# A change to a kernel

A Trainium2 kernel in Tile for eight cores. Each change is traced through the code before it is run; then its result is given, and at the end why.

## The inputs

From the reference program:

~~~python
D_MODEL = 2048
BATCH = 1
SEQ = 256
DEPTH = 1
RET_QK_DIM = 128
RET_V_DIM = 256
RET_HEADS = D_MODEL // RET_V_DIM
RET_QK_WIDTH = RET_HEADS * RET_QK_DIM
RET_WIDTH = RET_HEADS * RET_V_DIM
CHUNK = 128
DIFF_HEAD_DIM = 128
DIFF_V_DIM = 2 * DIFF_HEAD_DIM
DIFF_HEADS = D_MODEL // DIFF_V_DIM
DIFF_QK_WIDTH = DIFF_HEADS * 2 * DIFF_HEAD_DIM
DIFF_WIDTH = DIFF_HEADS * DIFF_V_DIM
Q_BLOCK = 128
ROPE_THETA = 10000.0
NORM_EPS = 1e-6
SUBLN_EPS = 1e-5
SPLIT_SIZES = (RET_QK_WIDTH, RET_QK_WIDTH, RET_WIDTH, RET_WIDTH,
               DIFF_QK_WIDTH, DIFF_QK_WIDTH, DIFF_WIDTH, DIFF_WIDTH,
               D_MODEL, D_MODEL)
SPLIT_POINTS = tuple(int(v) for v in np.cumsum(SPLIT_SIZES)[:-1])
IN_WIDTH = int(sum(SPLIT_SIZES))
kernel_name = 'hybrid_retention_diffattn_gated_block'
_drawn_inputs = setup_float32
def setup_float32(seed: int = 0) -> dict:
    key = jax.random.key(0)
    ks = jax.random.split(key, 12)
    f32 = jnp.float32
    x = jax.random.normal(ks[0], (BATCH, SEQ, D_MODEL), f32)
    norm_w = 1.0 + 0.02 * jax.random.normal(ks[1], (DEPTH, D_MODEL), f32)
    w_in = jax.random.normal(ks[2], (DEPTH, D_MODEL, IN_WIDTH), f32) * D_MODEL ** -0.5
    w_ret_up = jax.random.normal(ks[3], (DEPTH, RET_WIDTH, D_MODEL), f32) * RET_WIDTH ** -0.5
    w_diff_up = jax.random.normal(ks[4], (DEPTH, DIFF_WIDTH, D_MODEL), f32) * DIFF_WIDTH ** -0.5
    w_out = jax.random.normal(ks[5], (DEPTH, D_MODEL, D_MODEL), f32) * D_MODEL ** -0.5
    lambda_q1 = 0.1 * jax.random.normal(ks[6], (DEPTH, DIFF_HEAD_DIM), f32)
    lambda_k1 = 0.1 * jax.random.normal(ks[7], (DEPTH, DIFF_HEAD_DIM), f32)
    lambda_q2 = 0.1 * jax.random.normal(ks[8], (DEPTH, DIFF_HEAD_DIM), f32)
    lambda_k2 = 0.1 * jax.random.normal(ks[9], (DEPTH, DIFF_HEAD_DIM), f32)
    subln_w = 1.0 + 0.02 * jax.random.normal(ks[10], (DEPTH, DIFF_V_DIM), f32)
    final_norm_w = 1.0 + 0.02 * jax.random.normal(ks[11], (D_MODEL,), f32)
    return {'x': x, 'norm_w': norm_w, 'w_in': w_in, 'w_ret_up': w_ret_up,
            'w_diff_up': w_diff_up, 'w_out': w_out, 'lambda_q1': lambda_q1,
            'lambda_k1': lambda_k1, 'lambda_q2': lambda_q2, 'lambda_k2': lambda_k2,
            'subln_w': subln_w, 'final_norm_w': final_norm_w}
def setup_float32(seed=0):
    import zlib
    import numpy as np
    out = dict(_drawn_inputs(seed))
    spreads = {}
    factors = {'norm_w': 3.48,
     'lambda_q1': 30.988,
     'lambda_q2': 4.15,
     'lambda_k2': 5.648,
     'subln_w': 22.432,
     'final_norm_w': 8.457,
     'lambda_k1': 2.671}
    for name, (base, spread) in spreads.items():
        noise = np.random.default_rng([zlib.crc32(name.encode()), seed]).standard_normal(out[name].shape)
        drawn = base * np.exp(spread * noise) if base else spread * noise
        out[name] = jnp.asarray(drawn.astype(out[name].dtype))
    for name, factor in factors.items():
        out[name] = (out[name] * factor).astype(out[name].dtype)
    return out
def setup_inputs():
    return {k: jnp.asarray(v).astype(jnp.bfloat16) for k, v in setup_float32(0).items()}
~~~

## The kernel

This version passes the check below.

~~~python
import contextlib
import math
import numpy as np
import concourse.bass as bass
import concourse.tile as tile
from concourse import masks, mybir
from concourse.replica_groups import get_cc_xor_peer_info
F32 = mybir.dt.float32
BF16 = mybir.dt.bfloat16
F16 = mybir.dt.float16
ALU = mybir.AluOpType
ACT = mybir.ActivationFunctionType
AX = mybir.AxisListType
D = 2048
S = 256
P = 128
KT = 16
R8 = ("core_a", "core_b", "hbm")
GROUPS = [list(range(8))]
def input_shard_spec():
    return {
        "w_ret_up": (None, None, R8),
        "w_diff_up": (None, None, R8),
        "w_out": (None, None, R8),
    }
def _tables():
    pos = np.arange(S, dtype=np.float64)
    ret_f = np.exp(-math.log(10000.0) * np.linspace(0.0, 1.0, 64))
    rope_f = 10000.0 ** (-np.arange(0, 128, 2) / 128.0)
    tabs = np.zeros((64, 4, S), np.float32)
    for i, f in enumerate((ret_f, rope_f)):
        ang = (pos[:, None] * f[None, :]).T
        tabs[:, 2 * i] = np.cos(ang)
        tabs[:, 2 * i + 1] = np.sin(ang)
    dec = np.zeros((8, P, 256), np.float32)
    k = np.arange(P)[:, None]
    j = np.arange(S)[None, :]
    for h in range(8):
        lg = np.log1p(-np.exp2(-5.0 - h))
        dec[h] = np.where(j >= k, np.exp(lg * np.maximum(j - k, 0)), 0.0)
    return tabs.astype(np.float16), dec.astype(np.float16)
def kernel(tc: tile.TileContext, ins: dict, outs: list) -> None:
    nc = tc.nc
    with (
        tc.tile_pool(name="cst", bufs=1) as cst,
        tc.tile_pool(name="wts", bufs=1) as wts,
        tc.tile_pool(name="act", bufs=1) as act,
        tc.tile_pool(name="ps", bufs=8, space=bass.MemoryType.PSUM) as psp,
        tc.manual_schedule(),
        contextlib.ExitStack() as es,
    ):
        _body(tc, nc, ins, outs, cst, wts, act, psp, es)
def _body(tc, nc, ins, outs, cst, wts, act, psp, es):
    V, A, G, T, SY = nc.vector, nc.scalar, nc.gpsimd, nc.tensor, nc.sync
    tabs_np, dec_np = _tables()
    tabs_d = nc.inline_tensor(tabs_np, name="rot_tabs")
    dec_d = nc.inline_tensor(dec_np, name="decay_tab")
    x = ins["x"].rearrange("o (t p) d -> p (o t) d", p=P)
    w_in = ins["w_in"].rearrange("o (k p) n -> p (o k) n", p=P)
    out = outs[0].rearrange("o (t p) d -> p (o t) d", p=P)
    def bank(name, shape, dt=F32):
        return psp.tile(shape, dt, name=name, tag="bank")
    def f2k(name, shape):
        return act.tile(shape, F32, name=name, tag="f2k", bufs=8)
    zero = cst.tile([P, 512], BF16, name="zero")
    V.memset(zero[:], 0.0)
    ident = cst.tile([P, P], BF16, name="ident")
    masks.make_identity(nc, ident[:])
    xchunks = [(0, 2), (2, 4)]
    xs = {}
    def loadx(i, eng):
        a, b = xchunks[i]
        t = act.tile([P, 2, (b - a) * P], BF16, name=f"x{i}")
        eng.dma_start(out=t[:], in_=x[:, :, a * P:b * P])
        for k in range(a, b):
            xs[k] = (t, k - a)
    wd, wq, wv = {}, {}, {}
    def view(off, n, stride):
        w = n * 8
        j0, dj = off // w, stride // w
        return w_in.rearrange("p k (j c) -> p k j c", c=w)[:, :, j0:j0 + dj + 1:dj, :]
    def dma2(eng, t, src):
        if t.shape[1] == 1 or len(t.shape) == 3:
            eng.dma_start(out=t[:], in_=src)
        else:
            for j in range(2):
                eng.dma_start(out=t[:, :, j, :], in_=src[:, :, j, :])
    def w1_parts(ks, pid, alloc=True):
        a, b = ks
        n = b - a
        h256 = bass.ds(pid * 256, 256)
        qa, qb = {0: (0, 2), 1: (0, 0)}.get(a, ks)
        d = q = v = None
        if alloc:
            d = wts.tile([P, n, 2, 256], BF16, name=f"wd{a}")
            if qb > qa:
                q = wts.tile([P, qb - qa, 256], BF16, name=f"wq{a}")
            v = wts.tile([P, n, 2, 256], BF16, name=f"wv{a}")
            for i in range(n):
                wd[a + i] = (d, i)
                wv[a + i] = (v, i)
            for i in range(qb - qa):
                wq[qa + i] = (q, i)
        return (
            (d, view(6144, 256, 2048)[:, a:b, :, h256]),
            (q, w_in[:, qa:qb, 0:2048][:, :, bass.ds((pid % 2) * 1024 + (pid // 2) * 256, 256)] if qb > qa else None),
            (v, view(2048, 256, 8192)[:, a:b, :, h256]),
        )
    pid_a = A.partition_id()
    pid_v = V.partition_id()
    loadx(0, SY)
    loadx(1, SY)
    nw_raw = cst.tile([KT, P], BF16, name="nw_raw")
    G.dma_start(out=nw_raw[:], in_=ins["norm_w"].rearrange("o (k p) -> (o k) p", p=P))
    pid = SY.partition_id()
    p0, p1 = w1_parts((0, 1), pid_a), w1_parts((1, 2), pid_a)
    q0, q1 = w1_parts((0, 1), pid, False), w1_parts((1, 2), pid, False)
    dma2(A, *p0[0])
    dma2(A, *p1[0])
    x_pair = act.tile([P, 2, 2 * P], BF16, name="x_pair")
    A.dma_start(out=x_pair[:], in_=x[:, :, 512:1024][:, :, bass.ds((pid_a % 2) * 256, 256)])
    dma2(A, *p0[1])
    dma2(SY, p0[2][0], q0[2][1])
    dma2(SY, p1[2][0], q1[2][1])
    c2, c4, c8, c12 = (w1_parts(ks, pid) for ks in ((2, 4), (4, 8), (8, 12), (12, 16)))
    a2 = w1_parts((2, 4), pid_a, False)
    dma2(A, c2[0][0], a2[0][1])
    warm = cst.tile([P, 1], F32, name="warm")
    A.activation(warm[:], zero[:, 0:1], ACT.Exp)
    tabs = cst.tile([64, 4, S], F16, name="tabs")
    for i in (1, 2):
        dma2(SY, *c2[i])
    x_own = act.tile([P, 2, P], BF16, name="x_own")
    SY.dma_start(out=x_own[:], in_=x[:, :, D // 2:][:, :, bass.ds(pid * 128, 128)])
    dma2(SY, *c4[0])
    dma2(SY, *c4[2])
    dma2(SY, *c4[1])
    dma2(SY, *c8[0])
    dma2(SY, *c8[1])
    dma2(SY, *c8[2])
    dma2(SY, *c12[1])
    SY.dma_start(out=tabs[:, 0:2, :], in_=tabs_d[:, 0:2, :])
    dma2(SY, *c12[0])
    SY.dma_start(out=tabs[:, 2:4, :], in_=tabs_d[:, 2:4, :])
    for a in (0, 2):
        dma2(SY, c12[2][0][:, a:a + 2], c12[2][1][:, a:a + 2])
    h256 = bass.ds(pid * 256, 256)
    wz, wg = {}, {}
    xres = cst.tile([P, 2, 256], BF16, name="xres")
    fw = cst.tile([P, 256], BF16, name="fw")
    lam_raw = cst.tile([6, P], BF16, name="lam_raw")
    dec = cst.tile([P, 384], F16, name="dec")
    def load_z(a, n):
        t = wts.tile([P, n, 2, 256], BF16, name=f"wz{a}")
        for i in range(n):
            wz[a + i] = (t, i)
        return t, view(4096, 256, 8192)[:, a:a + n, :, h256]
    dma2(SY, *load_z(0, 4))
    dma2(SY, *load_z(4, 4))
    SY.dma_start(out=dec[:, 0:256], in_=dec_d[bass.ds(pid, 1), :, :].rearrange("o p n -> p (o n)"))
    wu = {}
    def load_up(nm, eng, halves=(0, 8)):
        if nm not in wu:
            wu[nm] = wts.tile([P, KT, 256], BF16, name=nm)
        src = ins[nm].rearrange("o (k p) n -> p (o k) n", p=P)
        for a in halves:
            eng.dma_start(out=wu[nm][:, a:a + 8, :], in_=src[:, a:a + 8, :])
    cmask = cst.tile([P, P], BF16, name="cmask")
    masks.make_causal_mask(nc, cmask[:], mask_val=-1e30)
    ones = cst.tile([P, P], F32, name="ones")
    G.memset(ones[:], 1.0)
    onesb = cst.tile([P, P], BF16, name="onesb")
    G.memset(onesb[:], 1.0)
    mhalf = cst.tile([P, 2], F32, name="mhalf")
    G.memset(mhalf[:], -0.5)
    epsf = cst.tile([P, 1], F32, name="epsf")
    G.memset(epsf[:], 1e-6)
    def rsqrt_cols(name, ss, inv_n, eps):
        m = cst.tile([P, 2], F32, name=name + "_m")
        G.tensor_scalar(m[:], ss[:], inv_n, eps, ALU.mult, ALU.add)
        r = cst.tile([P, 2], F32, name=name)
        G.tensor_tensor(r[:], m[:], mhalf[:], ALU.pow)
        return r
    o_ret = act.tile([P, 8, 2, S], BF16, name="o_ret")
    o_diff = act.tile([P, 8, 2, S], BF16, name="o_diff")
    ms = [[act.tile([P, 8, P], BF16, name=f"m_{hf}{cb}") for cb in range(2)] for hf in range(2)]
    h_all = [act.tile([P, 8, 128], F32, name=f"h_{i}") for i in range(2)]
    ss_all = [act.tile([P, 8, n], F32, name=f"ss_{i}") for i, n in ((0, 2), (1, 3))]
    xg = act.tile([P, 8, P + 4], F32, name="xg")
    xq = act.tile([P, 2, 2, P], F32, name="xq")
    rg = act.tile([P, S], BF16, name="rg")
    shared = [t[:] for t in (xg, xq, rg, o_ret, o_diff, *ms[0], *ms[1], *h_all, *ss_all)]
    cc = es.enter_context(tc.collective(replica_groups=GROUPS, shared_outs=shared, sems=12))
    def gather(i, dst, src, pat, wait=()):
        cc.remote_dma_broadcast_einops(dst[:], src[:], remote_sem=cc.sems[i], repeat=pat)
        if wait is not None:
            got = wait or (dst,)
            cc.wait_inc(cc.sems[i], 16 * len(got), acquire=[t[:] for t in got])
    p_dq = bank("p_dq", [P, 2, S])
    p_dk = bank("p_dk", [P, 2, S])
    p_rqk = bank("p_rqk", [P, 2, S])
    p_v = [bank(f"p_v{rt}", [P, 512]) for rt in range(2)]
    for i in range(4):
        pb = (p_dq, p_dk, p_rqk)[i % 3]
        T.matmul(pb[:].rearrange("p a s -> p (a s)"), zero[:, 0:P], zero[:], start=True, stop=i < 1)
    nwp = bank("nwp", [P, KT], BF16)
    nw = cst.tile([P, KT], F32, name="nw")
    ident2 = cst.tile([P, P], BF16, name="ident2")
    V.tensor_scalar(ident2[:], ident[:], 2.0, None, ALU.mult)
    xT = {}
    pt = {}
    ssp = cst.tile([P, 2, 2], F32, name="ssp")
    def squares(c):
        a, b = xchunks[c]
        for rt in range(2):
            junk = act.tile([P, 512], BF16, name="junk", bufs=2)
            A.activation(junk[:, 0:(b - a) * P], xs[a][0][:, rt, :], ACT.Square, accum_out=ssp[:, rt, c:c + 1])
    def transposes(c):
        a, b = xchunks[c]
        p = bank(f"xt{c}", [P, b - a, S], BF16)
        xt = xs[a][0]
        for i in range(b - a):
            for rt in range(2):
                T.transpose(p[:, i, rt * P:(rt + 1) * P], xt[:, rt, i * P:(i + 1) * P], ident[:])
        if c == 0:
            T.transpose(nwp[:], nw_raw[:], ident[:KT, :KT])
            V.tensor_copy(nw[:], nwp[:])
        for i in range(b - a):
            kt = a + i
            t = act.tile([P, S], BF16, name=f"xT{kt}")
            V.tensor_scalar(t[:], p[:, i, :], nw[:, kt:kt + 1], None, ALU.mult)
            xT[kt] = t
        squares(c)
    xo = act.tile([P, P + 4], F32, name="xo")
    par = pid_v % 2
    def swap(dst, src, si, parity):
        for arm in tc.SwitchCoreId([mybir.EngineType.Pool]):
            peer = get_cc_xor_peer_info(arm.logical, 1, node_id_4=arm.node_id_4)
            at = arm.logical % 2 if parity else slice(None)
            cc.remote_dma(dst[:, at], src[:, at], remote_sem=cc.sems[si], pid=peer.peer_pid,
                          routing_id=peer.peer_routing_id, dma_engine_mask=peer.peer_dma_mask)
        cc.wait_inc(cc.sems[si], 16, acquire=[dst[:]])
    def pair_block():
        p = bank("p_pair", [P, 2, S], BF16)
        for i in range(2):
            for rt in range(2):
                T.transpose(p[:, i, rt * P:(rt + 1) * P], x_pair[:, rt, i * P:(i + 1) * P], ident[:])
        nwq = cst.tile([P, 2], F32, name="nwq")
        V.tensor_copy(nwq[:].unsqueeze(1), nw[:, 4:8].rearrange("p (h k) -> p h k", k=2)[:, bass.ds(par, 1), :])
        for i in range(2):
            V.tensor_scalar(xq[:, bass.ds(par, 1), i, :].bitcast(BF16), p[:, i:i + 1, :], nwq[:, i:i + 1], None, ALU.mult)
        swap(xq, xq, 11, True)
        for i in range(4):
            xT[4 + i] = xq[:, i // 2, i % 2, :].bitcast(BF16)
        for rt in range(2):
            junk = act.tile([P, 512], BF16, name="junk", bufs=2)
            A.activation(junk[:, 0:256], x_pair[:, rt, :], ACT.Square, scale=0.5, accum_out=xo[:, P + 2 + rt:P + 3 + rt])
    def own_block():
        p = bank("p_own", [P, S], BF16)
        for rt in range(2):
            T.transpose(p[:, rt * P:(rt + 1) * P], x_own[:, rt, :], ident[:])
        nwo = cst.tile([P, 1], F32, name="nwo")
        V.tensor_copy(nwo[:], nw[:, 8:][:, bass.ds(pid_v, 1)])
        for rt in range(2):
            junk = act.tile([P, 512], BF16, name="junk", bufs=2)
            A.activation(junk[:, 0:P], x_own[:, rt, :], ACT.Square,
                         accum_out=xo[:, P + rt:P + rt + 1])
        V.tensor_scalar(xo[:, 0:P].bitcast(BF16), p[:, 0:S], nwo[:], None, ALU.mult)
        gather(9, xg, xo, "R p c -> S p R c")
        for i in range(8):
            xT[8 + i] = xg[:, i, 0:P].bitcast(BF16)
    def pass_qk(pb, sel, kts):
        for j in range(2):
            for kt in kts:
                if sel is None:
                    q, i = wq[kt]
                    w = q[:, i, j * P:(j + 1) * P]
                else:
                    d, i = wd[kt]
                    w = d[:, i, sel, j * P:(j + 1) * P]
                T.matmul(pb[:, j, :], w, xT[kt][:], start=False, stop=kt == KT - 1 and j == 1)
    def pass_v(kts, between=None):
        for rt in range(2):
            if rt and between:
                between()
            for kt in kts:
                v, i = wv[kt]
                T.matmul(p_v[rt][:], xT[kt][:, rt * P:(rt + 1) * P], v[:, i, :, :].rearrange("p j c -> p (j c)"),
                         start=kt == 0, stop=kt == KT - 1)
    def pass1(a, b):
        pass_qk(p_dq, 0, range(a, b))
        pass_qk(p_dk, 1, range(a, b))
        pass_qk(p_rqk, None, range(a, b))
        pass_v(range(a, b))
    transposes(0)
    transposes(1)
    pass_qk(p_dq, 0, range(0, 2))
    pass_qk(p_dk, 1, range(0, 2))
    pair_block()
    pass_qk(p_rqk, None, range(0, 2))
    pass_v(range(0, 2))
    pass_qk(p_dq, 0, range(2, 4))
    pass_qk(p_dk, 1, range(2, 4))
    pass_qk(p_rqk, None, range(2, 4))
    pass_v(range(2, 4), own_block)
    pass_qk(p_dq, 0, range(4, 8))
    pass_qk(p_dk, 1, range(4, 8))
    pass_v(range(4, 8))
    pass_qk(p_rqk, None, range(4, 8))
    pass_qk(p_dq, 0, range(8, 12))
    for i, nl in enumerate(("lambda_q1", "lambda_k1", "lambda_q2", "lambda_k2")):
        A.dma_start(out=lam_raw[i:i + 1, :], in_=ins[nl][0:1, :])
    A.dma_start(out=lam_raw[4:6, :], in_=ins["subln_w"].rearrange("o (e p) -> (o e) p", p=P))
    pass_qk(p_dk, 1, range(8, 12))
    ss = cst.tile([P, 2], F32, name="ss")
    ssl = cst.tile([P, 2], F32, name="ssl")
    V.tensor_reduce(ssl[:], ssp[:], AX.X, ALU.add)
    V.tensor_reduce(ss[:], xg[:, :, P:P + 4].rearrange("p r (k t) -> p t r k", k=2), AX.XY, ALU.add)
    V.tensor_tensor(ss[:], ss[:], ssl[:], ALU.add)
    r = rsqrt_cols("r", ss, 1.0 / D, 1e-6)
    rhi = cst.tile([P, 2], BF16, name="rhi")
    V.tensor_copy(rhi[:], r[:])
    rlo = cst.tile([P, 2], F32, name="rlo")
    V.tensor_tensor(rlo[:], r[:], rhi[:], ALU.subtract)
    dgs = act.tile([P, 2, 2, P], BF16, name="dgs")
    for i, src in enumerate((r, rlo)):
        for rt in range(2):
            V.tensor_scalar(dgs[:, i, rt, :], ident[:], src[:, rt:rt + 1], None, ALU.mult)
    hr = cst.tile([P, 2], F32, name="hr")
    V.tensor_scalar(hr[:], r[:], 0.5, None, ALU.mult)
    pass_qk(p_rqk, None, range(8, 12))
    def row_bcast():
        rb_ps = bank("rb_ps", [P, S])
        for i in range(2):
            T.matmul(rb_ps[:], onesb[:], dgs[:, i, :, :].rearrange("p t c -> p (t c)"), start=i == 0, stop=i == 1)
        A.copy(rb[:], rb_ps[:])
        for i, E in ((0, V), (2, G)):
            for q in (0, 64):
                E.tensor_tensor(tabr[q:q + 64, i:i + 2, :], tabs[:, i:i + 2, :],
                                rb[0:64].unsqueeze(1).broadcast_to([64, 2, S]), ALU.mult)
    rb = cst.tile([P, S], F32, name="rb")
    tabr = cst.tile([P, 4, S], F32, name="tabr")
    lp = bank("lp", [P, 6], BF16)
    T.transpose(lp[:], lam_raw[:], ident[:6, :6])
    lt = cst.tile([P, 6], F32, name="lt")
    V.tensor_copy(lt[:], lp[:])
    lj = cst.tile([P, 2], F32, name="lj")
    V.tensor_tensor(lj[:], lt[:, 0:4:2], lt[:, 1:4:2], ALU.mult)
    pass_v(range(8, 12), row_bcast)
    pass_qk(p_rqk, None, range(12, 16))
    ls = bank("ls", [P, 2])
    T.matmul(ls[:], ones[:], lj[:], start=True, stop=True)
    le = cst.tile([P, 2], F32, name="le")
    A.activation(le[:], ls[:], ACT.Exp)
    nlam = cst.tile([P, 1], F32, name="nlam")
    pass_qk(p_dq, 0, range(12, 16))
    pass_qk(p_dk, 1, range(12, 16))
    pass_v(range(12, 14))
    pass_v(range(14, 16))
    def rotary(name, pb, ti, swap):
        cos = tabr[:, ti:ti + 1, :].broadcast_to([P, 2, S])
        sin = tabr[:, ti + 1:ti + 2, :].broadcast_to([P, 2, S])
        t1 = f2k(name + "_t1", [P, 2, S])
        t2 = f2k(name + "_t2", [P, 2, S])
        if swap:
            sw = f2k(name + "_sw", [P, 2, S])
            A.activation(sw[0:64], pb[64:128], ACT.Copy, scale=-1.0)
            A.activation(sw[64:128], pb[0:64], ACT.Copy)
        else:
            V.scalar_tensor_tensor(t2[0:64], pb[64:128], -1.0, sin[64:128], ALU.mult, ALU.mult)
            V.tensor_tensor(t2[64:128], pb[0:64], sin[0:64], ALU.mult)
        V.tensor_tensor(t1[:], pb[:], cos, ALU.mult)
        if swap:
            V.tensor_tensor(t2[:], sw[:], sin, ALU.mult)
        return t1, t2
    def rotated(name, ts, E):
        o = act.tile([P, 2, S], BF16, name=name)
        E.tensor_tensor(o[:], ts[0][:], ts[1][:], ALU.add)
        return o
    p_z = [bank(f"p_z{rt}", [P, 512]) for rt in range(2)]
    def zproj(n0, n1):
        for n in range(n0, n1):
            ha, m = divmod(n, KT)
            rt, i8 = divmod(m, 8)
            kt = ha * 8 + i8
            w, i = wz[kt]
            T.matmul(p_z[rt][:], xT[kt][:, rt * P:(rt + 1) * P], w[:, i, :, :].rearrange("p j c -> p (j c)"),
                     start=kt == 0, stop=kt == KT - 1)
    p_g = {}
    def gproj(n0, n1):
        for n in range(n0, n1):
            b, m = divmod(n, 2 * KT)
            cb, kt = divmod(m, KT)
            if n % (2 * KT) == 0:
                p_g[b] = bank(f"p_g{b}", [P, 2, S])
            w, i = wg[kt]
            T.matmul(p_g[b][:, cb, :], w[:, i, b, cb * P:(cb + 1) * P], xT[kt][:], start=kt == 0, stop=kt == KT - 1)
    if True:
        rt1, rt2 = rotary("rqk", p_rqk, 0, False)
        rsend = act.tile([P, S], BF16, name="rsend")
        rqk = act.tile([P, 2, S], BF16, name="rqk")
        own, other = bass.ds(par, 1), bass.ds(1 - par, 1)
        V.tensor_tensor(rsend[:].unsqueeze(1), rt1[:, other, :], rt2[:, other, :], ALU.add)
        swap(rg, rsend, 10, False)
        t, src = load_z(8, 8)
        V.memset(t[:, 0, 0, 0:1], 0.0)
        V.tensor_tensor(rqk[:, own, :], rt1[:, own, :], rt2[:, own, :], ALU.add)
        dma2(SY, t, src)
        vg = view(14336, 256, 2048)[:, :, :, h256]
        gt = [wts.tile([P, 8, 2, 256], BF16, name=f"wg{a}") for a in (0, 8)]
        for b in range(2):
            for n, t in enumerate(gt):
                SY.dma_start(out=t[:, :, b, :], in_=vg[:, n * 8:n * 8 + 8, b, :])
                for i in range(8):
                    wg[n * 8 + i] = (t, i)
        load_up("w_ret_up", SY)
        load_up("w_diff_up", SY, (0,))
        dq = rotated("dq", rotary("dq", p_dq, 2, True), G)
        G.tensor_copy(dec[:, 256:384], dec[:, 0:128])
        dk = rotated("dk", rotary("dk", p_dk, 2, True), V)
        vv = []
        for rt in range(2):
            t = act.tile([P, 512], BF16, name=f"v{rt}")
            A.activation(t[:], p_v[rt][:], ACT.Copy, scale=r[:, rt:rt + 1])
            vv.append(t)
        V.tensor_copy(rqk[:, other, :], rg[:].unsqueeze(1))
        zproj(0, 7)
        V.tensor_tensor(nlam[:], le[:, 1:2], le[:, 0:1], ALU.subtract)
        V.tensor_scalar(nlam[:], nlam[:], -0.2, None, ALU.add)
        scale = 128.0 ** -0.5
        sds = []
        for qb in range(2):
            n = 128 * (qb + 1)
            sd = bank(f"s_d{qb}", [P, 2, n])
            for c in range(2):
                T.matmul(sd[:, c, :], dq[:, c, qb * P:(qb + 1) * P], dk[:, c, 0:n], start=True, stop=True)
            sds.append(sd)
        s_ret = bank("s_ret", [P, 384])
        T.matmul(s_ret[:, 0:256], rqk[:, 1, 0:128], rqk[:, 0, :], start=True, stop=True)
        T.matmul(s_ret[:, 256:384], rqk[:, 1, 128:256], rqk[:, 0, 128:256], start=True, stop=True)
        attn = act.tile([P, 384], BF16, name="attn")
        soft = []
        for qb in range(2):
            sd = sds[qb]
            n = 128 * (qb + 1)
            V.tensor_tensor(sd[:, :, n - P:n], sd[:, :, n - P:n], cmask[:].unsqueeze(1).broadcast_to([P, 2, P]), ALU.add)
            mx = cst.tile([P, 2], F32, name=f"mx{qb}")
            V.tensor_reduce(mx[:], sd[:], AX.X, ALU.max)
            nb = cst.tile([P, 2], F32, name=f"nb{qb}")
            V.tensor_scalar(nb[:], mx[:], -scale, None, ALU.mult)
            pe = act.tile([P, 2, 128 * (qb + 1)], BF16, name=f"pe{qb}")
            sm = cst.tile([P, 2], F32, name=f"sm{qb}")
            for c in range(2):
                A.activation(pe[:, c, :], sd[:, c, :], ACT.Exp, bias=nb[:, c:c + 1], scale=scale,
                             accum_out=sm[:, c:c + 1])
            soft.append((pe, sm))
        pT_ret = act.tile([P, 384], BF16, name="pT_ret")
        V.scalar_tensor_tensor(pT_ret[:], s_ret[:], scale, dec[:], ALU.mult, ALU.mult)
        zproj(7, 18)
        for qb in range(2):
            n = 128 * (qb + 1)
            pe, sm = soft[qb]
            rc = cst.tile([P, 2], F32, name=f"rc{qb}")
            V.reciprocal(rc[:], sm[:])
            rl = cst.tile([P, 1], F32, name=f"rl{qb}")
            V.tensor_tensor(rl[:], rc[:, 1:2], nlam[:], ALU.mult)
            t1 = act.tile([P, n], F32, name=f"at{qb}")
            V.tensor_scalar(t1[:], pe[:, 1, :], rl[:], None, ALU.mult)
            a0 = 128 * qb
            V.scalar_tensor_tensor(attn[:, a0:a0 + n], pe[:, 0, :], rc[:, 0:1], t1[:], ALU.mult, ALU.add)
        def head_out(nm, pT, vcol):
            o_ps = bank(nm + "_o", [P, 2, 256])
            vs = [vv[rt][:, vcol:vcol + 256] for rt in range(2)]
            T.matmul(o_ps[:, 0, :], pT[:, 0:128], vs[0], start=True, stop=True)
            T.matmul(o_ps[:, 1, :], pT[:, 128:256], vs[0], start=True, stop=False)
            T.matmul(o_ps[:, 1, :], pT[:, 256:384], vs[1], start=False, stop=True)
            return o_ps
        def head_stat(nm, o_ps, eps, gain):
            so = cst.tile([P, 2], F32, name=nm + "_so")
            for qb in range(2):
                junk = act.tile([P, 256], BF16, name="junk2", bufs=2)
                A.activation(junk[:], o_ps[:, qb, :], ACT.Square, accum_out=so[:, qb:qb + 1])
            rs = rsqrt_cols(nm + "_rs", so, 1.0 / 256, eps)
            sc = cst.tile([P, 2], F32, name=nm + "_sc")
            return sc, rs, gain
        def head_scale(sc, rs, gain):
            V.scalar_tensor_tensor(sc[:], rs[:], gain, hr[:], ALU.mult, ALU.mult)
            return sc
        def head_gate(ogs, qb, o_ps, sc, zz):
            og = act.tile([P, 256], BF16, name="og", bufs=4)
            V.scalar_tensor_tensor(og[:], o_ps[:, qb, :], sc[:, qb:qb + 1], zz[qb], ALU.mult, ALU.mult)
            ogs.append(og)
        def head_send(nm, ogs, dst, si, wt=None):
            oT_ps = bank(nm + "_oT", [P, 2, S], BF16)
            for qb in range(2):
                for eb in range(2):
                    T.transpose(oT_ps[:, eb, qb * P:(qb + 1) * P], ogs[qb][:, eb * P:(eb + 1) * P], ident[:])
            oT = act.tile([P, 2, S], BF16, name=nm + "_oTs")
            if wt is None:
                A.copy(oT[:], oT_ps[:])
            else:
                for eb in range(2):
                    A.activation(oT[:, eb, :], oT_ps[:, eb, :], ACT.Copy, scale=wt[:, eb:eb + 1])
            gather(si, dst, oT, "R p e s -> S p R e s")
        o_r = head_out("hr", pT_ret, 0)
        sc_r = head_stat("hr", o_r, 1e-6, 1.0)
        zproj(18, 24)
        at_ps = bank("at_ps", [P, 384], BF16)
        for b in range(3):
            T.transpose(at_ps[:, b * P:(b + 1) * P], attn[:, b * P:(b + 1) * P], ident[:])
        pT_diff = act.tile([P, 384], BF16, name="pT_diff")
        A.copy(pT_diff[:], at_ps[:])
        zproj(24, 27)
        o_d = head_out("hd", pT_diff, 256)
        sc_d = head_stat("hd", o_d, 1e-5, 0.8)
        zproj(27, 32)
        zr, zd, og_r, og_d = [], [], [], []
        for rt in range(2):
            th = f2k("th", [P, 512])
            A.activation(th[:], p_z[rt][:], ACT.Tanh, scale=hr[:, rt:rt + 1])
            zz = act.tile([P, 512], BF16, name=f"zz{rt}")
            V.scalar_tensor_tensor(zz[:], th[:], 1.0, p_z[rt][:], ALU.add, ALU.mult)
            zr.append(zz[:, 0:256])
            zd.append(zz[:, 256:512])
            if rt == 0:
                sc_r = head_scale(*sc_r)
            head_gate(og_r, rt, o_r, sc_r, zr)
        sc_d = head_scale(*sc_d)
        for rt in range(2):
            head_gate(og_d, rt, o_d, sc_d, zd)
        gproj(0, 21)
        head_send("hr", og_r, o_ret, 0)
        gproj(21, 27)
        head_send("hd", og_d, o_diff, 1, lt[:, 4:6])
        G.memset(wu["w_diff_up"][:, 8, 0:1], 0.0)
        load_up("w_diff_up", SY, (8,))
        SY.dma_start(out=xres[:], in_=x[:, :, h256])
        SY.dma_start(out=fw[:], in_=ins["final_norm_w"][h256].unsqueeze(0).broadcast_to([P, 256]))
        load_up("w_out", SY)
        gproj(27, 32)
        tg = []
        def gate(b):
            gr = f2k(f"gr{b}", [P, 2, S])
            V.tensor_tensor(gr[:], p_g[b][:], rb[:].unsqueeze(1).broadcast_to([P, 2, S]), ALU.mult)
            t = act.tile([P, 2, S], F32, name=f"tg{b}")
            A.activation(t[:], gr[:], ACT.Tanh, scale=0.5)
            tg.append(t)
        gate(0)
        gproj(32, 64)
        gate(1)
        A.activation(warm[:], epsf[:], ACT.Sqrt)
        u_ret = bank("u_ret", [P, 2, S])
        u_d = [[bank(f"u_d{hf}{cb}", [P, P]) for cb in range(2)] for hf in range(2)]
        def up_ret(cb, rows):
            for kt in range(KT):
                T.matmul(u_ret[:, cb, rows], wu["w_ret_up"][:, kt, cb * P:(cb + 1) * P],
                         o_ret[:, kt // 2, kt % 2, rows], start=kt == 0, stop=kt == KT - 1)
        def up_diff(hf, cb):
            rows = slice(hf * P, (hf + 1) * P)
            for kt in range(KT):
                T.matmul(u_d[hf][cb][:], wu["w_diff_up"][:, kt, cb * P:(cb + 1) * P],
                         o_diff[:, kt // 2, kt % 2, rows], start=kt == 0, stop=kt == KT - 1)
        m1 = f2k("m1", [P, 2, S])
        def mix_ret(cbs, rows):
            V.scalar_tensor_tensor(m1[:, cbs, rows], tg[0][:, cbs, rows], 1.0, u_ret[:, cbs, rows], ALU.add, ALU.mult)
        def mix(hf, cb):
            rows = slice(hf * P, (hf + 1) * P)
            m2 = act.tile([P, P], F32, name=f"m2{hf}{cb}")
            V.scalar_tensor_tensor(m2[:], tg[1][:, cb, rows], 1.0, u_d[hf][cb][:], ALU.add, ALU.mult)
            mx = act.tile([P, P], BF16, name=f"mix{hf}{cb}")
            V.tensor_tensor(mx[:], m2[:], m1[:, cb, rows], ALU.add)
            gather(MSEM[hf][cb], ms[hf][cb], mx, "R p s -> S p R s", () if hf else ms[hf] if cb else None)
        MSEM = [[2, 2], [3, 4]]
        r0, r1, full = slice(0, P), slice(P, S), slice(0, S)
        up_ret(0, full)
        up_ret(1, r0)
        mix_ret(slice(0, 2), r0)
        for cb in range(2):
            up_diff(0, cb)
            mix(0, cb)
        up_ret(1, r1)
        mix_ret(slice(0, 2), r1)
        for cb in range(2):
            up_diff(1, cb)
            mix(1, cb)
        hps = {}
        def residual(hf, i):
            c0, n = pieces[hf][i]
            hps[hf, c0] = bank(f"hp{hf}{c0}", [P, n])
            if on_pe(hf, i):
                T.matmul(hps[hf, c0][:], ident2[:], xres[:, hf, c0:c0 + n], start=True, stop=False)
        pieces = [[(0, 128), (128, 128)], [(0, 128), (128, 64), (192, 64)]]
        hq = [cst.tile([P, len(p)], F32, name=f"hq{i}") for i, p in enumerate(pieces)]
        on_pe = lambda hf, i: hf == 1
        ssem = [5, 6]
        dsem = [7, 8]
        def out_part(hf, i, between=None):
            c0, n = pieces[hf][i]
            hp = hps[hf, c0]
            cols = slice(c0, c0 + n)
            for k in range(KT):
                kt, w = 2 * (k % 8) + k // 8, ms[hf][k // 8][:, k % 8, :]
                T.matmul(hp[:], w, wu["w_out"][:, kt, cols], start=k == 0 and not on_pe(hf, i), stop=k == KT - 1)
            hs = act.tile([P, n // 2], F32, name=f"hs{hf}{c0}")
            junk = act.tile([P, 256], BF16, name="junk3", bufs=2)
            last = i == len(pieces[hf]) - 1
            hv, half = hp, 0.5
            if not on_pe(hf, i):
                hv, half = act.tile([P, n], F32, name=f"hv{hf}{c0}"), 1.0
                V.scalar_tensor_tensor(hv[:], hp[:], 0.5, xres[:, hf, cols], ALU.mult, ALU.add)
            def square():
                A.activation(junk[:, 0:n], hv[:], ACT.Square, scale=half, accum_out=hq[hf][:, i:i + 1])
                if last:
                    send(ssem[hf], ss_all[hf][:], hq[hf][:])
            if last:
                square()
                if between:
                    between()
            V.scalar_tensor_tensor(hs[:].bitcast(BF16), hv[:], half, fw[:, cols], ALU.mult, ALU.mult)
            send(dsem[hf], h_all[hf][:, :, c0 // 2:(c0 + n) // 2], hs[:], False)
            if last:
                cc.wait_inc(cc.sems[dsem[hf]], 16 * (i + 1), acquire=[h_all[hf][:]])
            if not last:
                square()
                if between:
                    between()
        def send(si, dst, src, wait=True):
            cc.remote_dma_broadcast_einops(dst, src, remote_sem=cc.sems[si], repeat="R p c -> S p R c")
            if wait:
                cc.wait_inc(cc.sems[si], 16, acquire=[dst])
        def rms_a(nm, sums):
            fs = cst.tile([P, 1], F32, name="fs" + nm)
            V.tensor_reduce(fs[:], sums, AX.XY, ALU.add)
            fm = cst.tile([P, 1], F32, name="fm" + nm)
            A.activation(fm[:], fs[:], ACT.Sqrt, scale=1.0 / D, bias=epsf[:])
            return fs, fm
        def rms_b(nm, fm):
            fr = cst.tile([P, 1], F32, name="fr" + nm)
            V.reciprocal(fr[:], fm[:])
            return fr
        def scale_piece(hf, fr, a, b, eng):
            hv = h_all[hf][:, a:b, :].bitcast(BF16)
            dst = out[:, hf, :].rearrange("p (r c) -> p r c", c=256)[:, a:b, :]
            V.tensor_scalar(hv, hv, fr[:], None, ALU.mult)
            eng.dma_start(out=dst, in_=hv)
        st = {}
        def stat0():
            st["fm"] = rms_a("0", ss_all[0][:])[1]
        def scale0():
            st["fr"] = rms_b("0", st["fm"])
            scale_piece(0, st["fr"], 0, 3, SY)
        for hf in range(2):
            for i in range(len(pieces[hf])):
                residual(hf, i)
        out_part(0, 0)
        out_part(0, 1)
        out_part(1, 0, stat0)
        out_part(1, 1)
        out_part(1, 2, scale0)
        scale_piece(0, st["fr"], 3, 8, SY)
        fs1, fm1 = rms_a("1", ss_all[1][:])
        fr1 = rms_b("1", fm1)
        scale_piece(1, fr1, 0, 2, SY)
        scale_piece(1, fr1, 2, 4, A)
        scale_piece(1, fr1, 4, 6, SY)
        scale_piece(1, fr1, 6, 8, A)
~~~

## The check

Each version is built for the chip and then run in the instruction-level simulator with its race detector on. The run must end, and the outputs must be finite and agree with the reference within bounds. A version can fail by a data race, a semaphore race, a deadlock, NaN or inf, wrong values, a read of memory that it has not written, or a refusal by the build. The simulator fills memory that was never written with NaN and refuses most reads of bytes that still belong to an earlier tile. Tile gives a tile its slot at its first write; tiles of one tag take their slots in the order in which the code first writes them, while other ready work may be reordered; a deadlock over slots is found when the kernel is built.

## Change 1, to the kernel above

~~~diff
--- before.py
+++ after.py
@@ -185,7 +185,7 @@
     o_diff = act.tile([P, 8, 2, S], BF16, name="o_diff")
     ms = [[act.tile([P, 8, P], BF16, name=f"m_{hf}{cb}") for cb in range(2)] for hf in range(2)]
     h_all = [act.tile([P, 8, 128], F32, name=f"h_{i}") for i in range(2)]
-    ss_all = [act.tile([P, 8, n], F32, name=f"ss_{i}") for i, n in ((0, 2), (1, 3))]
+    ss_all = [act.tile([P, 8, n], F32, name=f"ss_{i}") for i, n in ((0, 4), (1, 3))]
     xg = act.tile([P, 8, P + 4], F32, name="xg")
     xq = act.tile([P, 2, 2, P], F32, name="xq")
     rg = act.tile([P, S], BF16, name="rg")
@@ -589,8 +589,9 @@
             hps[hf, c0] = bank(f"hp{hf}{c0}", [P, n])
             if on_pe(hf, i):
                 T.matmul(hps[hf, c0][:], ident2[:], xres[:, hf, c0:c0 + n], start=True, stop=False)
-        pieces = [[(0, 128), (128, 128)], [(0, 128), (128, 64), (192, 64)]]
-        hq = [cst.tile([P, len(p)], F32, name=f"hq{i}") for i, p in enumerate(pieces)]
+        pieces = [[(0, 128), (128, 64), (192, 64)], [(0, 128), (128, 64), (192, 64)]]
+        hq = [cst.tile([P, n], F32, name=f"hq{i}") for i, n in enumerate((4, 3))]
+        G.memset(hq[0][:], 0.0)
         on_pe = lambda hf, i: hf == 1
         ssem = [5, 6]
         dsem = [7, 8]
~~~

### Trace

1. Hunks.
 - Hunk 1: `ss_all[0]` goes from [P, 8, 2] to [P, 8, 4] F32. `ss_all[1]` stays [P, 8, 3].
 - Hunk 2a: `pieces[0]` goes from two pieces to `[(0, 128), (128, 64), (192, 64)]`. This touches the PSUM tiles `hp0…`, tag "bank", and the `last` test of `out_part`.
 - Hunk 2b: `hq[0]` becomes [P, 4] and `hq[1]` stays [P, 3]. `G.memset(hq[0][:], 0.0)` is new.

2. Do the shapes of the statistic still match? `send(ssem[hf], ss_all[hf][:], hq[hf][:])` uses "R p c -> S p R c". For hf 0 c = 4 on both sides, and for hf 1 c = 3. They match. `ss_all[0]` grows by 8·2·4 = 64 bytes a partition, too little to call for a space sum.

3. Is the memset legal and ordered? It is GpSimd on an SBUF tile in F32, with no PSUM operand. `accum_out=hq[hf][:, i:i + 1]` on ScalarE writes the same tile later in program order, so Tile adds the dependency. Column 3 would stay 0.0, harmless in a sum. Its GpSimd neighbours here are the remote sends, which touch other tiles. This hunk closes.

4. PSUM tiles from `residual`. The loop `for i in range(len(pieces[hf]))` now runs i = 0, 1, 2 for hf 0, naming hp00, hp0128, hp0192, each at most 128·4 = 512 bytes, so inside one bank. `on_pe` is false for hf 0, so nothing is written there, and a slot comes only with the first write. The hf 1 banks get their `ident2` matmul at once, as before. hp0192 needs a writer: only `out_part(0, 2)` could be one.

5. Who calls `out_part` with hf 0? The printed calls are `out_part(0, 0)`, `out_part(0, 1)`, `out_part(1, 0, stat0)`, `out_part(1, 1)`, `out_part(1, 2, scale0)`. No hunk touches these lines. There is no `out_part(0, 2)`, so hp0192 is never written and never takes a slot. No read of it follows either, so that bank alone does no harm.

6. By hand for hf 0, where `last = i == len(pieces[hf]) - 1` now means i == 2.
 - i = 0: c0 = 0, n = 128. 16 matmuls, `hv` from `hp` and `xres`, send of `h_all[0][:, :, 0:64]` on sem 7, then `square()` fills hq[0] column 0. `last` is false, so no statistic goes out.
 - i = 1: c0 = 128, n = 64. Send of columns 64:96 on sem 7, then `square()` fills column 1. `last` is false again.
 - i = 2 never runs. Columns 96:128 of `h_all[0]` are never sent, and hq[0] column 2 stays at the memset zero.

7. What went with the missing `last` trip? Both `send(ssem[hf], ss_all[hf][:], hq[hf][:])` with its `cc.wait_inc(cc.sems[5], 16, acquire=…)`, and `cc.wait_inc(cc.sems[dsem[hf]], 16 * (i + 1), acquire=[h_all[hf][:]])`. So sem 5 is neither incremented nor waited on, and sem 7 gets two broadcasts' increments that nobody waits for. No engine waits for an increment that never comes, so a hang does not follow from these lines.

8. Who writes `ss_all[0]` before its first read? It is listed in `shared`, which names it as a remote destination but puts no data in it. Its only data writer is the send of step 7, now unreachable on all eight cores, since all run the same code. `out_part(1, 0, stat0)` then reaches `between()`, and `rms_a("0", ss_all[0][:])` issues `V.tensor_reduce(fs[:], sums, AX.XY, ALU.add)` over all 32 words a partition. Those bytes have never been written; no line closes this. With the fill, fs, fm and fr would be NaN.

9. Later, `scale0` runs `scale_piece(0, st["fr"], 0, 3, SY)`, reading and rewriting `h_all[0][:, 0:3, :]`. Columns 96:128 are unwritten, and columns 0:96 arrive by peers' remote writes with no acquire before the read: an unordered access too. It comes after the `stat0` read in program order on the Vector engine.

10. The hf 1 half: three pieces and three calls, `last` at i = 2, `wait_inc(sems[8], 48)` against three sends, sem 6 at 16. It is intact.

11. Weighing. The certain fault met first is the reduction of `ss_all[0]`, which no schedule can fill. The NaN it yields, the unacquired `h_all[0]`, and the wholly missing columns come behind it. A builder that objects to a read without a writer would be naming the same fault; whether it does is not shown. The forecast is a failure by reading never-written memory in `stat0`, with NaN as the nearest alternative report.

Verdict before the run: it reads memory that it has not written, or goes out of bounds (chance of passing: 2 in 100).

### Result

The version read memory that it had not written, or went out of bounds.

~~~text
concourse.bass_interp.WorkerFailure: Worker process crashed during simulation: 4 (exit code 1)
Worker 4 raised RuntimeError: Attempt to read data for sbuf tensor ss_0_212 (id: 51) accessed memory that's uninitialized
~~~

## Trying a fix

Steps 5 to 8 found this fault. The message's `ss_0_212` is `ss_all[0]`, and worker 4 is one of eight cores running the same calls. The three-entry `pieces[0]` set it off. The repair must supply the missing call; hf 1 already has its three.

~~~diff
--- before.py
+++ after.py
@@ -656,4 +656,5 @@
         out_part(0, 0)
         out_part(0, 1)
+        out_part(0, 2)
         out_part(1, 0, stat0)
         out_part(1, 1)
~~~

The third call makes `last` true, so four words from each core fill `ss_all[0]`, and the wait for 48 on sem 7 matches three sends of 16. `h_all[0]` columns 96:128 arrive too. One more bank, hp0192, takes a slot: six output banks fit in eight, after the banks of the up projections are read. The split `hv` and `hs` tiles keep their byte total. The zero in column 3 leaves the sum right, so a pass is likely. Chance of passing: 93 in 100.

The patched version passed the check.

The pass confirms that with the third call the run ends and the outputs agree within bounds, the unsent columns of step 9 included; it was not run on a chip. The patch cures the fault and adds only the work and the order of the third piece. It gives up no part of change 1. By the code, three pieces fill only three words of `hq[0]`. The fourth adds nothing to the sum, and its memset is needed because the send reads all four. Neither was tested alone.

## Why change 1 failed

The rule that decides the case, that a read needs an earlier write, is the checker's and stands in the message. In the earlier passing kernel `pieces[0]` had two entries, so `out_part(0, 1)` was the last trip and sent the sums before `stat0` read them. A chip would be harmed too (not run): by the code, the sum takes leftover bytes and a quarter of each core's columns for hf 0 is never computed.

The trace in hindsight. Steps 5 to 8 decided it and hold. The doubt in step 11, whether the builder would object first, is settled: the failure came during simulation. Step 9's second fault, the unsent columns and the missing acquire on `h_all[0]`, was not reported by the failing run; in the patched version `out_part(0, 2)` sends columns 96:128 and declares 48 on sem 7.

To carry over. When a list of pieces grows and its last entry triggers a send and its waits, check that the hand-written calls reach the new last index; otherwise the buffer that send fills is read unwritten.
